# Hybrid block: state-space mixing, spatial gating, product-key experts, gated output projection

A Trainium2 kernel in Tile, and a series of changes to it. Each change is traced through the code, then its result is given.

The kernel first runs the state-space branch and the spatial gating branch and adds both projections into `hsb`. It then scores 512 tokens against product keys with VectorE top-16 searches and a softmax over each head's 16 candidates held in `gates`. Tokens 128 to 511 take a dense path: `b_step` multiplies split weight blocks on TensorE, ScalarE applies Gelu into slots of `gab` (or spills to `fard`), a one-hot matmul loop writes the gates to `gd`, and a loop over 128 blocks accumulates in `yp`. Tokens 0 to 127 take a gather path through `idx`, `dots`, `act` and `y0`. Tile derives the semaphores and slot waits from each tile's accesses, and `tc.manual_schedule()` is entered once the constant tiles of `base` are set up.

## The inputs

The reference program's inputs, by name, type and shape:

~~~text
x: float32 [1, 512, 1024]
p: float32 [1, 1, 512, 256]
ln_mix_g: float32 [1, 1024]
w_in: float32 [1, 1024, 1536]
s5_a_re: float32 [1, 32, 64]
s5_a_im: float32 [1, 32, 64]
s5_log_dt: float32 [1, 32]
s5_b_re: float32 [1, 32, 64, 16]
s5_b_im: float32 [1, 32, 64, 16]
s5_c_re: float32 [1, 32, 16, 64]
s5_c_im: float32 [1, 32, 16, 64]
s5_d: float32 [1, 512]
glu_w: float32 [1, 512, 512]
glu_b: float32 [1, 512]
sgu_ln_g: float32 [1, 512]
sgu_ln_b: float32 [1, 512]
sgu_ws: float32 [1, 4, 128, 128]
sgu_b: float32 [1, 4, 128]
out_norm_ssm: float32 [1, 512]
out_norm_sgu: float32 [1, 512]
w_out: float32 [1, 1024, 1024]
ln_ffn_g: float32 [1, 1024]
peer_wq: float32 [1, 1024, 2048]
peer_keys: float32 [1, 8, 2, 128, 128]
peer_u: float32 [1, 16384, 1024]
peer_v: float32 [1, 16384, 1024]
ple_norm_g: float32 [1, 1024]
ple_w_gate: float32 [1, 1024, 1024]
ple_w_proj: float32 [1, 256, 1024]
final_g: float32 [1024]
~~~

## The kernel

This version passes the check below. Parts that the changes do not touch are left out, as marked.

~~~python
import math
from contextlib import ExitStack, nullcontext
import concourse.bass as bass
import concourse.tile as tile
from concourse import mybir
from concourse.masks import make_identity
from concourse._compat import with_exitstack
F32 = mybir.dt.float32
F32R = mybir.dt.float32r
BF16 = mybir.dt.bfloat16
I32 = mybir.dt.int32
U32 = mybir.dt.uint32
AF = mybir.ActivationFunctionType
ALU = mybir.AluOpType
AX = mybir.AxisListType
PSUM = bass.MemoryType.PSUM
P = 128
D = 1024
T = 512
NT = T // P
ND = D // P
DS = 512
NF = DS // P
NPAIR = 16
L = 4
NJ = T // L
H = 8
K = 16
NK = 128
EPS = 1e-6
NEG = -3.0e38
MAGIC = 12582912.0
NS = 128
TD = T - NS
TC = 32
NDC = TD // TC
RG = 4
AHEAD = 40
NAHEAD = AHEAD + 2
HB = 4
NSC = 12
WB = 6
W8 = 4
BACK = "VVVV"
SCE = "VVVV"
WARM = 0
XNA = (0, 1, 2, 3)
U4S = "VVVV"
PR = {"bc": -100, "glu": 100, "pj": -250, "po": -20, "q": -200, "r": -400, "rhos": -150, "s0": 50, "tab": 150, "uw": -100, "wglu": 100, "wog": 300, "wos": 150, "x": -20}
RENG = "VVVV"
UEV = "AAAA"
LNE = "VVVV"
TG = 8
OB = 2
GBEG = 3
GEND = 8
WGE = "VVVVV"
TR = 2
W7 = "V"
SPC = 6
LASTP = slice(512, 768), slice(768, D)
SEND = 6
VPRE = 16
PRE0 = 18
PRE = 33
SPILL = 21
GPIECE = 256
FLEAD = 24
PREX = 2
PREY = 1
FAR = [AHEAD + 4 + i * (NK - 24 - AHEAD) // SPILL for i in range(SPILL)]
NPRE = AHEAD + SPILL
PREM = PRE + PREX + PREY
UORD = []
for _i in range(AHEAD):
    UORD.append(_i)
    if _i % 2 == 0 or _i < AHEAD - 4 and len(UORD) - _i - 1 < SPILL - (AHEAD - 4 - _i) // 2:
        if len(UORD) - _i - 1 < SPILL:
            UORD.append(FAR[len(UORD) - _i - 1])
UORD += [_b for _b in range(NK) if _b not in UORD]
assert sorted(UORD) == list(range(NK)) and set(UORD[:NPRE]) == set(range(AHEAD)) | set(FAR)
COLS = {}
_o = 0
# ... lines 84 to 87 left out
NCOL = _o
ROWS = {"ln_g": (0, 512), "ln_b": (512, 512), "ffn": (1024, 1024), "fin": (2048, 1024)}
NROW = 3072
NCAND = 16 + 7 * 8 + 8
@with_exitstack
def tile_hybrid_block(ctx: ExitStack, tc: tile.TileContext, x, p_t, cols_d, rows_d, w_in, s5_b, s5_c, glu_w, ws_t,
                      w_out, wq, keys_t, uv, ut, ple_wg, ple_wp, out):
    nc = tc.nc
    V, S, G, PE = nc.vector, nc.scalar, nc.gpsimd, nc.tensor
    base = ctx.enter_context(tc.tile_pool(name="base", bufs=1))
    ident = base.tile([P, P], F32, name="ident")
    make_identity(nc, ident)
    cols = base.tile([P, NCOL], F32, name="cols")
    nc.sync.dma_start(cols, cols_d)
    mhalf = base.tile([P, 16], F32, name="mhalf")
    G.memset(mhalf, -0.5)
    ones = base.tile([P, 2], F32, name="ones")
    G.memset(ones, 1.0)
    def col(name, j=0, n=1):
        o, _ = COLS[name]
        return cols[:, o + j:o + j + n]
    def row_tile(pool, name, t=None):
        o, n = ROWS[name]
        if t is None:
            t = pool.tile([P, n], F32, name="row_" + name)
        nc.sync.dma_start(t, bass.AP(tensor=rows_d.tensor, offset=rows_d.offset + o, ap=[[0, P], [1, n]]))
        return t
    def prio(name):
        return tc.high_priority(PR[name]) if PR.get(name) else nullcontext()
    small = ctx.enter_context(tc.tile_pool(name="small", bufs=4))
    ctx.enter_context(tc.manual_schedule())
    psums = ExitStack()
    psa, psb = (psums.enter_context(tc.tile_pool(name=n, bufs=4, space=PSUM)) for n in ("psa", "psb"))
    ps = psb
    def pst(name, pool=None):
        return (pool or ps).tile([P, 512], F32, name=name, tag="ps")
    def rstd_of(ss, n, inv):
        r = small.tile([P, n], F32, name="rstd", tag=f"rstd{n}")
        G.tensor_scalar(r, ss, inv, EPS, op0=ALU.mult, op1=ALU.add)
        G.tensor_tensor(r, r, mhalf[:, :n], op=ALU.pow)
        return r
    def mm3(o, lhs, rhs, start, stop):
        (lh, ll), (rh, rl) = lhs, rhs
        PE.matmul(o, lh, rh, start=start, stop=False)
        PE.matmul(o, lh, rl, start=False, stop=False)
        PE.matmul(o, ll, rh, start=False, stop=stop)
    def split_sb(hi, lo, src, eng=None, piece=GPIECE):
        S.copy(hi, src)
        if eng is not G:
            V.tensor_tensor(lo, src, hi.bitcast(F32), op=ALU.subtract)
            return
        h, l, s = (a if len(a.shape) == 2 else a.rearrange("p a b -> p (a b)") for a in (hi.bitcast(F32), lo, src))
        for o in range(0, l.shape[1], piece):
            sl = slice(o, o + piece)
            G.tensor_tensor(l[:, sl], s[:, sl], h[:, sl], op=ALU.subtract)
    def split_scaled(hi, lo, src, scale):
        S.activation(hi, src, AF.Copy, scale=scale)
        V.scalar_tensor_tensor(lo, src, scale, hi.bitcast(F32), op0=ALU.mult, op1=ALU.subtract)
    def w_load(src, nk, n):
        w = stage.tile([P, nk, n], F32, name="wstage", tag="wstage")
        nc.sync.dma_start(w, src.rearrange("(a p) n -> p a n", p=P))
        return w
    def w_split(w, pool, name, eng, tag=None, bufs=1):
        nk, n = w.shape[1], w.shape[2]
        hi = pool.tile([P, nk, n], F32R, name=name + "h", tag=(tag or name) + "h", bufs=bufs)
        lo = pool.tile([P, nk, n], F32R, name=name + "l", tag=(tag or name) + "l", bufs=bufs)
        split_sb(hi, lo, w, eng)
        return [(hi[:, a, :], lo[:, a, :]) for a in range(nk)]
    def cmul(e, o_re, o_im, ar, ai, br, bi, t1):
        e.tensor_tensor(t1, ai, bi, op=ALU.mult)
        e.tensor_tensor(o_re, ar, br, op=ALU.mult)
        e.tensor_tensor(o_re, o_re, t1, op=ALU.subtract)
        e.tensor_tensor(t1, ai, br, op=ALU.mult)
        e.tensor_tensor(o_im, ar, bi, op=ALU.mult)
        e.tensor_tensor(o_im, o_im, t1, op=ALU.add)
    dpool = ctx.enter_context(tc.tile_pool(name="dram", bufs=1, space=bass.MemoryType.DRAM))
    hs_ = ExitStack()
    hsb = hs_.enter_context(tc.tile_pool(name="hsb", bufs=1, side="right")).tile([P, NT, D], F32, name="hsb")
    front = ExitStack()
    fp = front.enter_context(tc.tile_pool(name="front", bufs=1))
    stage = front.enter_context(tc.tile_pool(name="stage", bufs=WB))
    s5 = ExitStack()
    sp = s5.enter_context(tc.tile_pool(name="s5", bufs=1, side="right"))
    fw = s5.enter_context(tc.tile_pool(name="fw", bufs=2, side="right"))
    win = ExitStack()
    wp = win.enter_context(tc.tile_pool(name="win", bufs=1))
    ysT = [fp.tile([P, T], F32, name=f"ysT{f}") for f in range(NF)]
    gu_ = fp.tile([P, NT, 512], F32, name="gu")
    gu = [gu_[:, i, :] for i in range(NT)]
    gv = [fp.tile([P, 512], F32, name=f"gv{i}") for i in range(NT)]
    u4 = sp.tile([P, NPAIR, NJ], F32, name="u4")
    b_pad = sp.tile([P, 2, NPAIR, 32], F32, name="b_pad")
    c_pad = sp.tile([P, 2, NPAIR, 32], F32, name="c_pad")
    w_proj = gu_.rearrange("p (a b) n -> p a (b n)", a=2)
    NW = 3 * ND // 2 + 2 + 2 * NF
    loads = [("z", cc) for cc in range(ND // 2)] + [("v", cc) for cc in range(ND // 2)] + [("g", 0), ("g", 2)] \
        + [("u", cc) for cc in range(ND // 2)] + [("o", c) for c in range(2 * NF)]
    WT, ORD = {}, list(loads)
    def load(n=NW):
        while loads and n and (len(ORD) - len(loads) < WB or ORD[len(ORD) - len(loads) - WB] not in WT):
            kind, c = k = loads.pop(0)
            if kind == "o":
                WT[k] = w_load(w_out[c * P:(c + 1) * P, :], 1, D)
            elif kind == "g":
                WT[k] = w_load(glu_w[c * P:(c + 2) * P, :], 2, DS)
            else:
                off = {"z": 0, "u": 512, "v": 1024}[kind]
                WT[k] = w_load(w_in[2 * c * P:(2 * c + 2) * P, off:off + 512], 2, 512)
            n -= 1
# ... lines 197 to 207 left out
    wsm = fp.tile([P, NF, P], F32, name="wsm")
    nc.sync.dma_start(wsm, ws_t)
    mt = sp.tile([P, L, 32], F32, name="mt")
    mj = sp.tile([P, NJ // NT], F32, name="mj")
    xr4 = sp.tile([P, NT, NJ // NT], F32, name="xr4")
    xr = fp.tile([P, NT], F32, name="xr")
# ... lines 214 to 221 left out
    G.tensor_tensor(xr4, mj[:, None, :].to_broadcast([P, NT, NJ // NT]), xr[:, :, None].to_broadcast([P, NT, NJ // NT]),
                    op=ALU.mult)
    pts = [pst("ptr", psa if c in XNA else psb) for c in range(ND)]
    xn = [wp.tile([P, T], F32, name=f"xn{c}") for c in range(ND)]
    for i in range(NT):
        for c in range(ND):
            PE.transpose(pts[c][:, i * P:(i + 1) * P], hsb[:, i, c * P:(c + 1) * P], ident)
    for c in range(ND):
        S.activation(xn[c], pts[c], AF.Copy, scale=col("ln_mix", c))
    class Later:
        def __init__(self):
            self.ops = []
        def __getattr__(self, name):
            return lambda *a, **k: self.ops.append((name, a, k))
        def play(self, n):
            for name, a, k in self.ops[:n]:
                getattr(V, name)(*a, **k)
            del self.ops[:n]
    def play(a, b, upto=0):
        while len(a.ops) > upto:
            a.play(1)
            b.play(1)
    pq = [P, NPAIR]
    W = V
    cnt = [0]
    def pt16(name=None):
        cnt[0] += 1
        return sp.tile(pq, F32, name=name or f"s5p{cnt[0]}")
    def g_ts(o, i, s1, s2, op0, op1=None):
        if op1 is None:
            W.tensor_scalar(o, i, s1, None, op0=op0)
        else:
            W.tensor_scalar(o, i, s1, s2, op0=op0, op1=op1)
    def g_tt(o, a, b, op):
        W.tensor_tensor(o, a, b, op=op)
    LN2H, LN2L = 0.693359375, -2.12194440e-4
    def round_(o, i):
        g_ts(o, i, MAGIC, None, ALU.add)
        g_ts(o, o, MAGIC, None, ALU.subtract)
    def exp16(src, name):
        xx, n, r, q = (sp.tile(pq, F32, name=f"e{z}", tag=f"e{z}") for z in "xnrq")
# ... lines 263 to 272 left out
        ni = sp.tile(pq, I32, name="eni", tag="eni")
        W.tensor_copy(ni, n)
        o = pt16(name)
        g_tt(o, q, ni.bitcast(F32), ALU.mult)
        return o
    lam_re, lam_im = col("a_re", 0, 16), col("a_im", 0, 16)
    dt = exp16(col("log_dt", 0, 16), "dt")
    ca, cb = Later(), Later()
    W = ca
# ... lines 282 to 284 left out
    W = cb
# ... lines 286 to 314 left out
    W = ca
    pwr = sp.tile([P, NPAIR, L], F32, name="pwr")
    pwi = sp.tile([P, NPAIR, L], F32, name="pwi")
# ... lines 318 to 326 left out
    def csquare(src):
        o = (pt16(), pt16())
        g_tt(t3, src[0], src[0], ALU.mult)
        g_tt(t4_, src[1], src[1], ALU.mult)
        W.scalar_tensor_tensor(o[1], src[0], 2.0, src[1], op0=ALU.mult, op1=ALU.mult)
        g_tt(o[0], t3, t4_, ALU.subtract)
        g_tt(t3, t3, t4_, ALU.add)
        g_tt(t3, t3, t3, ALU.mult)
        g_ts(t3, t3, -0.5, 1.5, ALU.mult, ALU.add)
        g_tt(o[0], o[0], t3, ALU.mult)
        g_tt(o[1], o[1], t3, ALU.mult)
        return o
# ... lines 339 to 352 left out
    rc = sp.tile([P, NPAIR, NJ], F32, name="rc")
    rs = sp.tile([P, NPAIR, NJ], F32, name="rs")
    G.memset(rc[:, :, 0:1], 1.0)
    G.memset(rs[:, :, 0:1], 0.0)
    def tables(e):
        tt = fw.tile([P, 3 * 4 * NJ], F32, name="tt", tag="sc", bufs=1)[:, 0:NPAIR * NJ // 2].rearrange(
            "p (a j) -> p a j", a=NPAIR)
        sq = csquare(csquare((e1c, e1s)))
        n = 1
        while n < NJ:
            cmul(e, rc[:, :, n:2 * n], rs[:, :, n:2 * n], rc[:, :, 0:n], rs[:, :, 0:n],
                 *(a[:, :, None].to_broadcast([P, NPAIR, n]) for a in sq), tt[:, :, 0:n])
            n *= 2
            if n < NJ:
                sq = csquare(sq)
    W = cb
# ... lines 369 to 372 left out
    prr, pri = (sp.tile([P, NPAIR, L - 1], F32, name=f"pr{z}") for z in "ri")
# ... lines 374 to 376 left out
    skip = sp.tile([P, NPAIR, 32], F32, name="skip")
    G.tensor_tensor(skip, ident[:, None, (L - 1) * 32:].to_broadcast([P, NPAIR, 32]),
                    col("d", 0, 16)[:, :, None].to_broadcast([P, NPAIR, 32]), op=ALU.mult)
    rhos = sp.tile([P, NPAIR, NJ], F32, name="rhos")
# ... lines 381 to 383 left out
    RR, QQ, WW, TT, PV, GG, HH = {}, {}, {}, {}, {}, {}, {}
    def s5_r(g, e):
        g4 = slice(4 * g, 4 * g + 4)
        rr, ri = (fw.tile([P, 4, L, 32], F32, name=f"rr{z}", bufs=2) for z in "ri")
        t3 = fw.tile([P, 4, L - 1, 32], F32, name="t3")
        one = lambda a: a[:, g4, None].to_broadcast([P, 4, 32])
        cmul(e, rr[:, :, 3, :], ri[:, :, 3, :], one(co_re), one(co_im), b_pad[:, 0, g4, :], b_pad[:, 1, g4, :],
             t3[:, :, 0, :])
        shp = [P, 4, L - 1, 32]
        cmul(e, rr[:, :, 0:3, :], ri[:, :, 0:3, :], prr[:, g4, :, None].to_broadcast(shp),
             pri[:, g4, :, None].to_broadcast(shp), rr[:, :, 3:4, :].to_broadcast(shp),
             ri[:, :, 3:4, :].to_broadcast(shp), t3)
        RR[g] = rr, ri
    def s5_q(g, V=V):
        g4 = slice(4 * g, 4 * g + 4)
        qr, nqi = (fw.tile([P, 4, L, 32], F32, name=f"q{z}") for z in "ri")
        tq = fw.tile([P, 4, L, 32], F32, name="tq", bufs=1)
# ... lines 401 to 409 left out
    def s5_par(g):
        rr, ri = RR.pop(g)
        flat = lambda a: a.rearrange("p t c -> p (t c)")
        t4 = fw.tile([P, 4, L, 32], F32, name="t4", bufs=3)
# ... lines 414 to 420 left out
        w4 = [fw.tile([P, 4, P], F32, name=f"w4{z}") for z in "ri"]
# ... lines 422 to 432 left out
    def s5_pv(g):
        w4 = WW.pop(g)
        pv = [pst("pv") for _ in range(2)]
        for z in range(2):
            for q in range(4):
                PE.matmul(pv[z][:, q * P:(q + 1) * P], w4[z][:, q, :], u4[:, 4 * g + q, :], start=True, stop=True)
        PV[g] = [a.rearrange("p (q j) -> p q j", q=4) for a in pv]
    def s5_scan(g):
# ... lines 441 to 443 left out
        sc = fw.tile([P, 3 * 4 * NJ], F32, name="sc", bufs=1).rearrange("p (z q j) -> p z q j", z=3, q=4)
        dre, dim_, tm = (sc[:, z] for z in range(3))
        gre, gim = (fw.tile([P, 4, NJ], F32, name=f"sg{z}", bufs=2) for z in range(2))
# ... lines 447 to 460 left out
    def s5_back(g, e):
        gre, gim = GG.pop(g)
        hre, him = (fw.tile([P, 4, NJ], F32, name=f"hs{z}", bufs=1) for z in range(2))
        tm2 = fw.tile([P, 4, NJ], F32, name="tm2", bufs=1)
        cmul(V if e == "V" else G, hre, him, rc[:, 4 * g:4 * g + 4, :], rs[:, 4 * g:4 * g + 4, :], gre, gim, tm2)
        HH[g] = hre, him
# ... lines 467 to 479 left out
    def z_mm(cc):
        w = WT.pop(("z", cc))
        for f in range(NF):
            for a in range(2):
                c = 2 * cc + a
                PE.matmul(pz[f], w[:, a, f * P:(f + 1) * P], xn[c], start=c == 0, stop=c == ND - 1)
        load()
    def u4_copy(f):
        for q in range(4):
            for t in range(L):
                S.copy(u4[32 * t:32 * t + 32, f * 4 + q, :], pz[f][32 * q:32 * q + 32, t:T:L])
    def u4_scale(f):
        uf = u4[:, 4 * f:4 * f + 4, :]
        V.tensor_tensor(uf, uf, x4[:, None, :].to_broadcast([P, 4, NJ]), op=ALU.mult)
    pjd = dpool.tile([NT, P, D], F32, name="pjd")
# ... lines 495 to 518 left out
    def fill(n):
        for _ in range(n):
            next(fill_, None)
    def norm_v(i):
        st = small.tile([P, NF, 6], F32, name="bnst")
        mv = small.tile([P, NF, 2], F32, name="bnmv")
        for h in range(NF):
            V.bn_stats(st[:, h, :], gv[i][:, h * P:(h + 1) * P])
            V.bn_aggr(mv[:, h, :], st[:, h, :])
        r = small.tile([P, NF], F32, name="lnr")
        G.tensor_scalar(r, mv[:, :, 1], 1.0, EPS, op0=ALU.mult, op1=ALU.add)
        G.tensor_tensor(r, r, mhalf[:, :NF], op=ALU.pow)
        return mv, r
    def norm_v2(i, mv, r):
        for h in range(NF):
            sl = slice(h * P, (h + 1) * P)
            V.tensor_scalar(gv[i][:, sl], gv[i][:, sl], mv[:, h, 0:1], r[:, h:h + 1], op0=ALU.subtract, op1=ALU.mult)
        V.tensor_tensor(gv[i], gv[i], ln_g, op=ALU.mult)
        V.tensor_tensor(gv[i], gv[i], ln_b, op=ALU.add)
# ... lines 538 to 540 left out
    z_mm(1)
    px = pst("px")[:, 0:P]
    PE.matmul(px, mt.rearrange("p t c -> p (t c)"), xr4.rearrange("p i j -> p (i j)"), start=True, stop=True)
    x4 = sp.tile([P, NJ], F32, name="x4")
# ... lines 545 to 554 left out
    u4_copy(0)
    cb.play(len(cb.ops) - 2)
    u4_scale(0)
    cb.play(2)
# ... lines 559 to 575 left out
    for c in (0, 2):
        w_glu += w_split(WT.pop(("g", c)), fp, f"wglu{c}", V)
        load()
    s5_back(0, "V")
# ... lines 580 to 604 left out
    rp_ = late.enter_context(tc.tile_pool(name="late", bufs=1, side="right"))
    ysp = []
    def ys_split(f):
        hi, lo = (rp_.tile([P, T], F32R, name=f"ys{z}{f}") for z in "hl")
        split_sb(hi, lo, ysT[f])
        ysp.append((hi, lo))
    wo = {}
    def wo_split(c):
        wo[c] = w_split(WT.pop(("o", c)), rp_, f"wo{c}", V)[0]
        load()
    mixs = []
    def glu_mm(fo):
        pg = pst("pg")
        for f in range(NF):
            wh, wl = w_glu[f]
            mm3(pg, (wh[:, fo * P:(fo + 1) * P], wl[:, fo * P:(fo + 1) * P]), ysp[f], f == 0, f == NF - 1)
        return pg
    def glu_gate(fo, pg):
        sg = rp_.tile([P, T], F32, name="sg", bufs=3)
        S.activation(sg, pg, AF.Sigmoid, bias=col("glu_b", fo))
        V.tensor_tensor(ysT[fo], ysT[fo], sg, op=ALU.mult)
    def glu_mix(fo):
        hi, lo = (rp_.tile([P, T], F32R, name=f"mix{z}{fo}") for z in "hl")
        split_scaled(hi, lo, ysT[fo], col("on_ssm", fo))
        mixs.append((hi, lo))
        S.activation(ysT[fo], ysT[fo], AF.Square)
    def mix_v(i):
        pm = pst("pm")
        for h in range(NF):
            PE.matmul(pm[:, h * P:(h + 1) * P], wsm[:, h, :], gv[i][:, h * P:(h + 1) * P], start=True, stop=True)
        return pm
    def mix_v2(i, pm):
        for h in range(NF):
            sl = slice(h * P, (h + 1) * P)
            V.scalar_tensor_tensor(gu[i][:, sl], pm[:, sl], col("bs", h), gu[i][:, sl], op0=ALU.add, op1=ALU.mult)
        ss = small.tile([P, 1], F32, name="ssg")
        S.activation(gv[i], gu[i], AF.Square, accum_out=ss)
        return rstd_of(ss, 1, 1.0 / DS)
    def out_mm(mix, c0, i, o):
        po = pst("po", psa)
        for c in range(NF):
            mh, ml = mix[c]
            wh, wl = wo[c0 + c]
            mm3(po, (mh[:, i * P:(i + 1) * P], ml[:, i * P:(i + 1) * P]),
                (wh[:, o * 512:(o + 1) * 512], wl[:, o * 512:(o + 1) * 512]), c == 0, c == NF - 1)
        return po
    fill(12)
    norm_v2(0, *nv[0])
# ... lines 653 to 669 left out
    mp = mid.enter_context(tc.tile_pool(name="mid", bufs=1))
    norm_v2(3, *nv[3])
    wo_split(2)
    wo_split(3)
    prs = pst("prs")
    for i in range(NT):
        for f in range(NF):
            PE.matmul(prs[:, 2 * i:2 * i + 2], ysT[f][:, i * P:(i + 1) * P], ones, start=f == 0, stop=f == NF - 1)
    rss = small.tile([P, 2 * NT], F32, name="rss")
# ... lines 679 to 686 left out
    hss = small.tile([P, 2 * NT], F32, name="hss")
    hr_ = []
    def po_s(i, o):
        hs = hsb[:, i, o * 512:(o + 1) * 512]
        V.scalar_tensor_tensor(hs, out_mm(mixs, 0, i, o), rss[:, 2 * i:2 * i + 1], hs, op0=ALU.mult, op1=ALU.add)
    def po_g(i):
        for o in range(2):
            hs = hsb[:, i, o * 512:(o + 1) * 512]
            V.tensor_tensor(hs, out_mm(mixg, NF, i, o), hs, op=ALU.add)
            S.activation(gv[o], hs, AF.Square, accum_out=hss[:, 2 * i + o:2 * i + o + 1])
        r = small.tile([P, 1], F32, name="rstd", tag="rstd1")
        V.tensor_scalar(hss[:, 2 * i:2 * i + 1], hss[:, 2 * i:2 * i + 1], 1.0 / D, EPS, op0=ALU.mult, op1=ALU.add)
        V.tensor_scalar(r, hss[:, 2 * i + 1:2 * i + 2], 1.0 / D, hss[:, 2 * i:2 * i + 1], op0=ALU.mult, op1=ALU.add)
        G.tensor_tensor(r, r, mhalf[:, :1], op=ALU.pow)
        hr_.append(r)
# ... lines 702 to 704 left out
    for k in range(1, 6):
        po_s(*divmod(k, 2))
    mixg = []
    for c in range(NF):
        pt = pst("ptr")
        for i in range(NT):
            PE.transpose(pt[:, i * P:(i + 1) * P], gu[i][:, c * P:(c + 1) * P], ident)
        hi, lo = (mp.tile([P, T], F32R, name=f"mixg{z}{c}") for z in "hl")
        split_scaled(hi, lo, pt, col("on_sgu", c))
        mixg.append((hi, lo))
    for k in range(6, 8):
        po_s(*divmod(k, 2))
    for i in range(NT):
        po_g(i)
# ... lines 719 to 722 left out
    ps = ctx.enter_context(tc.tile_pool(name="ps", bufs=6, space=PSUM, reuse_waits="tile"))
    ps2 = ctx.enter_context(tc.tile_pool(name="ps2", bufs=2, space=PSUM, reuse_waits="tile"))
    peer = ExitStack()
    hrow0 = peer.enter_context(tc.tile_pool(name="hrow0", bufs=1)).tile([P, D], F32, name="hrow0")
    ub = peer.enter_context(tc.tile_pool(name="ub", bufs=2))
    pp = peer.enter_context(tc.tile_pool(name="peer", bufs=1))
    idx = pp.tile([P, H * K], I32, name="idx")
    gates = [pp.tile([P, H * K], F32, name="gate0")]
    gab = peer.enter_context(tc.tile_pool(name="gab", bufs=1)).tile([P, NAHEAD * TD], F32, name="gab")
    hd = dpool.tile([NT, P, D], F32, name="hd")
    gd = dpool.tile([P, NK // RG, NDC, RG * TC], F32, name="gd")
    fard = dpool.tile([SPILL, P, TD], F32, name="fard")
    ret = ExitStack()
    rp = ret.enter_context(tc.tile_pool(name="ret", bufs=1))
    keyno = rp.tile([P, TG // 2, NK, 2], BF16, name="keyno")
    fr = ret.enter_context(tc.tile_pool(name="far", bufs=2))
    qs = ExitStack()
    qp = qs.enter_context(tc.tile_pool(name="qp", bufs=1))
    iota = qp.tile([P, NK], F32, name="iota")
    G.iota(iota, pattern=[[1, NK]], base=0, channel_multiplier=0, allow_small_or_imprecise_dtypes=True)
    gates += [qp.tile([P, H * K], F32, name=f"gate{i}") for i in range(1, NT)]
    i12 = [qp.tile([P, 2, H * K], F32, name=f"i12_{i}") for i in range(NT)]
    tops = [qp.tile([P, H, K], F32, name=f"tops{i}") for i in range(NT)]
    number = qp.tile([P, K, K], BF16, name="number")
    qw = qs.enter_context(tc.tile_pool(name="qw", bufs=2))
    rw = qs.enter_context(tc.tile_pool(name="retw", bufs=2))
    ga, BS, QT = {}, {}, {}
    NB = 2 * H + NK
    def b_load(n):
        if n < NB:
            BS[n] = ub.tile([P, ND, P], F32, name="ust", bufs=3)
            nc.sync.dma_start(BS[n], wq[n] if n < 2 * H else ut[UORD[n - 2 * H]])
    def b_split(n, eng=G):
        if n < NB:
            hi = ub.tile([P, ND, P], F32R, name="uh")
            lo = ub.tile([P, ND, P], F32R, name="ul")
            split_sb(hi, lo, BS[n], eng if n < 2 * H + NPRE else V)
            BS[n] = hi, lo
    CAST = {}
    def b_cast(n):
        CAST[n] = ub.tile([P, ND, P], F32R, name="uh")
        S.copy(CAST[n], BS[n])
    def b_rest(n):
        hi = CAST.pop(n)
        lo = ub.tile([P, ND, P], F32R, name="ul")
        V.tensor_tensor(lo, BS[n], hi.bitcast(F32), op=ALU.subtract)
        BS[n] = hi, lo
    def b_mm(n):
        if n >= NB:
            return
        hi, lo = BS.pop(n)
        p_ = pst("pq", ps2)
        t0 = 0 if n < 2 * H else NS
        for c in range(ND):
            mm3(p_[:, 0:T - t0], (hi[:, c, :], lo[:, c, :]), (hn[c][0][:, t0:T], hn[c][1][:, t0:T]), c == 0, c == ND - 1)
        if n < 2 * H:
            QT[n] = qw.tile([P, T], F32, name="qt")
            S.copy(QT[n], p_)
        else:
            n = UORD[n - 2 * H]
            if n in FAR:
                t = fr.tile([P, TD], F32, name="far")
                S.activation(t, p_[:, 0:TD], AF.Gelu)
                nc.sync.dma_start(fard[FAR.index(n)], t)
            else:
                ga[n] = slot(n)
                S.activation(ga[n], p_[:, 0:TD], AF.Gelu)
    def slot(n):
        z = (n - NK) % NAHEAD
        return gab[:, z * TD:(z + 1) * TD]
    def far_load(n):
        ga[n] = slot(n)
        nc.sync.dma_start(ga[n], fard[FAR.index(n)])
    def b_step(n):
        b_load(n + 3)
        if n + 1 in CAST:
            b_rest(n + 1)
        else:
            b_split(n + 1)
        b_mm(n)
        if PREM <= n + 2 - 2 * H <= NPRE:
            b_cast(n + 2)
    keys = qw.tile([P, 2 * H, NK], F32, name="keys", bufs=1)
    hrow = [hrow0, *(ub.tile([P, D], F32, name="hrow" + z, tag=z) for z in ("uh", "ul")), gab[:, D:2 * D]]
    for n in range(3):
        b_load(n)
    g_ffn = row_tile(None, "ffn", gab[:, 0:D])
    nc.sync.dma_start(keys, keys_t)
# ... lines 811 to 814 left out
    hn4 = [[pp.tile([P, 4, T], F32R, name=f"hn{z}{c}") for z in "hl"] for c in range(2)]
    hn = [[a[:, c % 4, :] for a in hn4[c // 4]] for c in range(ND)]
    b_split(0, V)
    pts = [pst("ptr", ps2 if c < 2 else ps) for c in range(ND)]
    for c, i in [(c, i) for c in range(ND) for i in range(NT - 1)] + [(c, NT - 1) for c in range(ND)]:
        PE.transpose(pts[c][:, i * P:(i + 1) * P], hrow[i][:, c * P:(c + 1) * P], ident)
    for c in range(ND):
        if c == SPC:
            b_split(1)
# ... lines 824 to 828 left out
    def top16(lists):
        lists = [(v, d, x, rw.tile([P, P], F32, name="scr", bufs=4)[:, 0:x.shape[-1]]) for v, d, x in lists]
        for v, d, x, y in lists:
            V.max(v[:, 0:8], x)
        for v, d, x, y in lists:
            V.match_replace(y, v[:, 0:8], x, NEG)
        for v, d, x, y in lists:
            V.max(v[:, 8:16], y)
        for v, d, x, y in lists:
            V.max_index(d[:, 0:8], v[:, 0:8], x)
        for v, d, x, y in lists:
            V.max_index(d[:, 8:16], v[:, 8:16], y)
    def choose(i, h0, s16, i16, between=None):
        fid = rw.tile([P, 2, HB, K], BF16, name="fid")
        V.tensor_copy(fid, i16.rearrange("p h z k -> p z h k"))
        cand = rw.tile([P, HB, NCAND], F32, name="cand")
# ... lines 845 to 850 left out
        ci = rw.tile([P, HB, K], U32, name="ci")
# ... lines 852 to 854 left out
        pos, ia, t8 = (rw.tile([P, HB, K], F32, name=n) for n in ("pos", "ia", "t8"))
        iab = rw.tile([P, 2, HB, K], BF16, name="iab")
# ... lines 857 to 868 left out
        oh = rw.tile(shp, BF16, name="oh", bufs=1)
        V.tensor_tensor(oh, number[:, None].to_broadcast(shp), flat(iab)[:, :, None, :].to_broadcast(shp), op=ALU.is_equal)
        V.tensor_tensor(oh, oh, flat(fid)[:, :, :, None].to_broadcast(shp), op=ALU.mult)
        n = K // 2
        while n > 1:
            V.tensor_tensor(oh[:, :, 0:n], oh[:, :, 0:n], oh[:, :, n:2 * n], op=ALU.add)
            n //= 2
        V.tensor_tensor(i12[i][:, :, h0 * K:(h0 + HB) * K].rearrange("p z (h k) -> p z h k", h=HB),
                        oh[:, :, 0].rearrange("p (z h) k -> p z h k", z=2), oh[:, :, 1].rearrange("p (z h) k -> p z h k", z=2),
                        op=ALU.add)
    def softmax_a(i):
        g3 = gates[i].rearrange("p (h k) -> p h k", h=H)
        V.tensor_tensor(g3, tops[i], tops[i][:, :, 0:1].to_broadcast([P, H, K]), op=ALU.subtract)
    def softmax_b(i):
        g3 = gates[i].rearrange("p (h k) -> p h k", h=H)
        zs = small.tile([P, H], F32, name="zs")
        V.tensor_reduce(zs, g3, axis=AX.X, op=ALU.add)
        V.reciprocal(zs, zs)
        V.tensor_tensor(g3, g3, zs[:, :, None].to_broadcast([P, H, K]), op=ALU.mult)
    order = list(range(NS // P, NT)) + list(range(NS // P))
    psc = {}
    b_load(3)
    b_mm(0)
    for blk in range(2 * H):
        b_step(blk + 1)
        h, b = divmod(blk, 2)
        hb = h // HB * HB
        if blk % (2 * HB) == 0:
            s16 = [rw.tile([P, HB, 2, K], F32, name=f"s16_{i}") for i in range(NT)]
            i16 = [rw.tile([P, HB, 2, K], U32, name=f"i16_{i}") for i in range(NT)]
        if b == 0:
            psc = [pst("psc") for _ in range(NT)]
        qt = QT.pop(blk)
        for i in range(NT):
            PE.matmul(psc[i][:, b * P:(b + 1) * P], qt[:, i * P:(i + 1) * P], keys[:, blk, :], start=True, stop=True)
        if b == 1:
            scs = {}
            for i in order:
                scs[i] = qw.tile([P, 2, P], F32, name="sc", bufs=NSC)
                S.copy(scs[i].rearrange("p a b -> p (a b)"), psc[i][:, 0:2 * P])
            for i in order:
                top16([(s16[i][:, h - hb, a, :], i16[i][:, h - hb, a, :], scs[i][:, a, :]) for a in range(2)])
            if hb == 0 and h == HB - 1:
                first = [(i, hb, s16[i], i16[i]) for i in order]
            elif hb:
                choose(*first.pop(0))
    done = 1
    def ahead(upto):
        nonlocal done
        while done < upto:
            b_step(2 * H + done)
            done += 1
    ahead(PRE0)
    for n, i in enumerate(order):
        choose(i, hb, s16[i], i16[i], lambda: softmax_a(i))
        ahead(PRE0 + (n + 1) * (PRE - PRE0) // NT)
    for i in order:
        S.activation(gates[i], gates[i], AF.Exp)
    ahead(PRE + PREX)
    for i in order:
        softmax_b(i)
    V.scalar_tensor_tensor(idx, i12[0][:, 0], float(NK), i12[0][:, 1], op0=ALU.mult, op1=ALU.add)
    def slots(i):
        trp = pst("trp")
        for z, src in enumerate((i12[i][:, 0], i12[i][:, 1], gates[i])):
            PE.transpose(trp[:, z * P:(z + 1) * P], src, ident)
        keyn = rp.tile([P, P // TG, 2, TG], BF16, name=f"keyn{i}")
        gpart = rp.tile([P, P // TG, 3, TG], BF16, name=f"gpart{i}")
        rest = rw.tile([P, P], F32, name="scr", bufs=4)
        g = trp[:, 2 * P:3 * P].rearrange("p (g t) -> p g t", t=TG)
        left = rest.rearrange("p (g t) -> p g t", t=TG)
        S.copy(gpart[:, :, 0], g)
        V.tensor_copy(keyn, trp[:, 0:2 * P].rearrange("p (z g t) -> p g z t", z=2, t=TG))
        V.tensor_tensor(left, g, gpart[:, :, 0], op=ALU.subtract)
        S.copy(gpart[:, :, 1], left)
        V.tensor_tensor(gpart[:, :, 2], left, gpart[:, :, 1], op=ALU.subtract)
        return keyn, gpart
    trs = {i: slots(i) for i in range(NS // P, NT)}
    qs.close()
    lp = ExitStack()
    vg = lp.enter_context(tc.tile_pool(name="vg", bufs=2, side="right"))
    VS, AS, GS, GR = {}, {}, {}, {}
    def v_load(r):
        st = vg.tile([P, D], F32, name="vst")
        nc.sync.dma_start(st, uv[r * P:(r + 1) * P, D:])
        VS[r] = st
    def g_load(r, n=NDC):
        if r % RG == 0:
            gr = vg.tile([P, NDC, RG, TC], F32, name="gread")
            nc.sync.dma_start(gr[:, 0:n].rearrange("p c r t -> p c (r t)"), gd[:, r // RG, 0:n, :])
            GR[r // RG] = gr
    gs = ExitStack()
    gw = gs.enter_context(tc.tile_pool(name="gw", bufs=2))
    steps = [(i, c, t0) for i in range(NS // P, NT) for c in range(P // TC) for t0 in range(0, TC, 4)]
    OH = {}
    def one_hots(n):
        i, c, t0 = steps[n * TG // 4]
        keyn, gpart = trs[i]
        g = (c * TC + t0) // TG
        o = gw.tile([P, 4, TG // 2, NK, 2], BF16, name="onehot", bufs=OB)
        flat = lambda a: a.rearrange("p z t r e -> p (z t) r e")
        two, three = [P, TG, NK, 2], [P, 3 * TG // 2, NK, 2]
        pairs = lambda a: a[:, g].rearrange("p z (t e) -> p (z t) e", e=2)[:, :, None, :]
        V.tensor_tensor(o[:, 2:4], keyno[:, None].to_broadcast([P, 2, TG // 2, NK, 2]), pairs(keyn).to_broadcast(two),
                        op=ALU.is_equal)
        V.tensor_tensor(flat(o[:, 0:3]), o[:, 2:3].to_broadcast([P, 3, TG // 2, NK, 2]), pairs(gpart).to_broadcast(three),
                        op=ALU.mult)
        OH[n] = o
    one_hots(0)
    ahead(PREM)
    for n, (i, c, t0) in enumerate(steps):
        gn, ga0 = n * 4 // TG, n * 4 % TG
        if ga0 == 0 and (gn + 1) * TG < 4 * len(steps):
            one_hots(gn + 1)
        if n == len(steps) - VPRE:
            v_load(0)
            v_load(1)
        if t0 == 0:
            stg = gw.tile([P, NK, TC], F32, name="stg")
        pg = pst("pgm")
        o = OH[gn]
        for a in range(4):
            for z in range(3):
                t, e = divmod(ga0 + a, 2)
                PE.matmul(pg[:, a * P:(a + 1) * P], o[:, 3, t, :, e], o[:, z, t, :, e], start=z == 0, stop=z == 2)
        S.copy(stg[:, :, t0:t0 + 4].rearrange("p r t -> p t r"), pg.rearrange("p (t r) -> p t r", t=4))
        if n == len(steps) - 1:
            V.tensor_copy(GR[0][:, NDC - 1], stg[:, 0:RG, :])
        if t0 + 4 == TC:
            nc.sync.dma_start(gd[:, :, (i * P - NS) // TC + c, :], stg.rearrange("p (a r) t -> p a (r t)", r=RG))
            if n == len(steps) - 1 - TC // 4:
                g_load(0, NDC - 1)
        ahead(PREM + (n + 1) * (NPRE - 1 - PREM) // len(steps))
    gs.close()
    ret.close()
    vb = lp.enter_context(tc.tile_pool(name="vb", bufs=2, reuse_waits="tile"))
    gp = lp.enter_context(tc.tile_pool(name="gath", bufs=3, reuse_waits="tile"))
    sg_ = lp.enter_context(tc.tile_pool(name="sparse", bufs=1, reuse_waits="tile"))
    y0 = sg_.tile([P, D], F32, name="y0", tag="y0")
    dots, act = (sg_.tile([P, H * K], F32, name=n) for n in ("dots", "act"))
    yp = [[pst("yp") for o in range(2)] for i in range(TD // P)]
    def gather(r):
        gt = gp.tile([P, 2 * D], F32, name="g")
        G.indirect_dma_start(out=gt, out_offset=None, in_=uv,
                             in_offset=bass.IndirectOffsetOnAxis(ap=idx[:, r:r + 1], axis=0))
        GS[r] = gt
    def v_split(r):
        st = VS[r]
        vh = vb.tile([P, D], F32R, name="vh")
        vl = vb.tile([P, D], F32R, name="vl")
        split_sb(vh, vl, st, V)
        VS[r] = vh, vl
    def a_gate(r):
        if r < NK:
            a3 = ga[r].rearrange("p (c t) -> p c t", c=NDC)
            V.tensor_tensor(a3, a3, GR[r // RG][:, :, r % RG, :], op=ALU.mult)
    def a_split(r):
        a_ = ga.pop(r)
        ah = vb.tile([P, TD], F32R, name="ah")
        al = vb.tile([P, TD], F32R, name="al")
        split_sb(ah, al, a_, V)
        AS[r] = ah, al
    def y_mm(r):
        ah, al = AS.pop(r)
        vh, vl = VS.pop(r)
        for i in range(TD // P):
            for o in range(2):
                sl, so = slice(i * P, (i + 1) * P), slice(o * 512, (o + 1) * 512)
                mm3(yp[i][o], (ah[:, sl], al[:, sl]), (vh[:, so], vl[:, so]), r == 0, r == NK - 1)
    def dot_step(k):
        V.scalar_tensor_tensor(GS[k][:, 0:D], GS[k][:, 0:D], 1.0, hrow0, op0=ALU.mult, op1=ALU.mult, accum_out=dots[:, k:k + 1])
    def act_step(k, n):
        S.activation(act[:, k:k + n], dots[:, k:k + n], AF.Gelu)
        V.tensor_tensor(act[:, k:k + n], act[:, k:k + n], gates[0][:, k:k + n], op=ALU.mult)
    def y_step(k):
        t = GS.pop(k)
        if k == 0:
            V.tensor_scalar(y0, t[:, D:], act[:, 0:1], None, op0=ALU.mult)
        else:
            V.scalar_tensor_tensor(y0, t[:, D:], act[:, k:k + 1], y0, op0=ALU.mult, op1=ALU.add)
    WG, PJ, hr_t = {}, {}, {}
    def wg_load(c):
        BS[NB + c] = ub.tile([P, ND, P], F32, name="ust", bufs=3).rearrange("p a b -> p (a b)")
        nc.sync.dma_start(BS[NB + c], ple_wg[c * P:(c + 1) * P, :])
    def wg_split(c, eng):
        eng = {"V": V, "G": G}[eng]
        if c < 2:
            hi, lo = (ub.tile([P, ND, P], F32R, name=z).rearrange("p a b -> p (a b)") for z in ("uh", "ul"))
        elif c == 5:
            hi = vg.tile([P, NDC * RG * TC], F32R, name="gread")[:, 0:D]
            lo = sg_.tile([P, D], F32R, name="wg5l", tag="y0")
        elif c < 5:
            g2 = gp.tile([P, 2 * D], F32R, name="g")
            hi, lo = g2[:, 0:D], g2[:, D:]
        else:
            hi, lo = (vb.tile([P, D], F32R, name=z) for z in ("vh", "vl"))
        w = BS.pop(NB + c)
        if eng is G:
            S.activation(w, w, AF.Copy, scale=col("ple", c))
# ... lines 1068 to 1071 left out
    def t_rows(i, c, pool=None):
        pt = pst("ptr", pool)
        for a in range(4):
            PE.transpose(pt[:, a * P:(a + 1) * P], hsb[:, i, (4 * c + a) * P:(4 * c + a + 1) * P], ident)
        hi, lo = (a[:, :, i * P:(i + 1) * P] for a in hn4[c])
        split_sb(hi, lo, pt.rearrange("p (a t) -> p a t", a=4))
    def t_norm(i):
        ss = small.tile([P, 1], F32, name="sst")
        junk = vg.tile([P, D], F32, name="vst")
        S.activation(junk, hsb[:, i, :], AF.Square, accum_out=ss)
        hr_t[i] = rstd_of(ss, 1, 1.0 / D)
    def t_gate(i, sl, pool=None):
        pg = pst("pg", pool)[:, 0:sl.stop - sl.start]
        for c in range(ND):
            hh, hl = hn[c]
            wh, wl = WG[c]
            mm3(pg, (hh[:, i * P:(i + 1) * P], hl[:, i * P:(i + 1) * P]), (wh[:, sl], wl[:, sl]), c == 0, c == ND - 1)
        return pg
    def pj_load(i):
        PJ[i] = ub.tile([P, ND, P], F32, name="ust", bufs=3).rearrange("p a b -> p (a b)")
        nc.sync.dma_start(PJ[i], pjd[i])
    def t_out(i, parts, pgs):
        pj, hs = PJ.pop(i), hsb[:, i, :]
        ss = small.tile([P, 4], F32, name="ssf")
        r = small.tile([P, 1], F32, name="rstd", tag="rstd1")
        for o, (sl, pg) in enumerate(zip(parts, pgs)):
            sg = vg.tile([P, D], F32, name="vst")[:, 0:sl.stop - sl.start]
# ... lines 1099 to 1102 left out
            V.tensor_tensor(pj[:, sl], hs[:, sl], hrow0[:, sl], op=ALU.mult)
            G.tensor_scalar(ss[:, o:o + 1] if o + 1 < len(parts) else r, ss[:, o:o + 1], 1.0 / D,
                            ss[:, o - 1:o] if o else EPS, op0=ALU.mult, op1=ALU.add)
        G.tensor_tensor(r, r, mhalf[:, :1], op=ALU.pow)
        for o in range(2):
# ... lines 1108 to 1112 left out
            nc.sync.dma_start(out[i * P:(i + 1) * P, sl], pj[:, sl])
    ns = [min(NK, NPRE + -(-(r + 1) * (NK - NPRE) // (NK - SEND))) for r in range(NK)]
    ks = []
    for r in range(NK):
# ... lines 1117 to 1120 left out
    kg = kd = 0
    nb = NPRE
    a_gate(0)
    a_split(0)
    v_split(0)
    a_gate(1)
    ahead(NPRE)
    for r in range(NK):
        if r + 2 < NK:
            v_load(r + 2)
        if r + 4 < NK:
            g_load(r + 4)
        if r + FLEAD in FAR:
            far_load(r + FLEAD)
        s0 = nb
        while nb < ns[r]:
            n = 2 * H + nb
            b_load(n + 3)
            if n + 3 >= NB:
                wg_load(n + 3 - NB)
            nb += 1
        while kg < min(NK, ks[r] + 2):
            gather(kg)
            kg += 1
# ... lines 1145 to 1148 left out
        for n in range(s0, nb):
            assert UORD[n] - NAHEAD < r
            b_split(2 * H + n + 1)
            b_mm(2 * H + n)
        k0 = kd
        while kd < ks[r]:
            dot_step(kd)
            kd += 1
# ... lines 1157 to 1172 left out
        if j == TR:
            t_rows(0, 0, ps2)
            t_rows(0, 1, ps2)
        if j == TR + 1:
            t_norm(0)
# ... lines 1178 to 1191 left out
    halves = [slice(0, 512), slice(512, D)]
    pgs = [t_gate(0, halves[0], ps2)]
    for i in range(1, NT):
        for c in range(2):
            t_rows(i, c)
        if i == 1:
            pgs.append(t_gate(0, halves[1], ps2))
    for i in range(1, NT):
        t_norm(i)
# ... lines 1201 to 1207 left out
_INS = ["x", "p_t", "cols", "rows", "w_in", "s5_b", "s5_c", "glu_w", "ws_t", "w_out", "wq", "keys_t", "uv", "ut", "ple_wg",
        "ple_wp"]
def _layout(i):
    import numpy as np
    z = {k: np.asarray(v) for k, v in i.items()}
    def colw(a):
        return a.reshape(-1, P).T
    def state(a):
        return a.reshape(NPAIR, 2, 64).transpose(1, 2, 0).reshape(P, NPAIR)
    o = {"x": z["x"][0], "p_t": z["p"][0, 0].T}
    d4 = np.broadcast_to(z["s5_d"][0].reshape(NPAIR, 32).T[None], (L, 32, NPAIR)).reshape(P, NPAIR)
# ... lines 1219 to 1224 left out
    def pad(re, im):
        a = np.zeros((2, 64, 2, NPAIR, 2, 16), re.dtype)
        for k, m in enumerate((re, im)):
            m = m.reshape(NPAIR, 2, 64, 16)
            for g in range(2):
                a[g, :, k, :, g, :] = m[:, g].transpose(1, 0, 2)
        return a.reshape(P, 2, NPAIR, 32)
# ... lines 1232 to 1243 left out
def kernel(**inputs):
# ... lines 1245 to 1252 left out
    for name in _INS:
        a = lay[name]
        arrays[f"in_{name}"] = a
        args.append(nc.dram_tensor(f"in_{name}", a.shape, _mybir.dt.from_np(a.dtype), kind="ExternalInput").ap())
    args.append(nc.dram_tensor("out_0", (T, D), F32, kind="ExternalOutput").ap())
# ... lines 1258 to 1262 left out
~~~

## The check

Each version is built for the chip and then run in the instruction-level simulator with its race detector on. The run must end, and the outputs must be finite and agree with the reference within bounds. A version can fail by a data race (a PSUM bank conflict among them), a semaphore race, a deadlock, NaN or inf, wrong values, a read of memory that it has not written, or a refusal by the build. The simulator fills memory that was never written with NaN and refuses most reads of bytes that still belong to an earlier tile. Tile gives a tile its slot at its first write; tiles of one tag take their slots in the order in which the code first writes them, while other ready work may be reordered; a deadlock over slots is found when the kernel is built.

## Change 1, to the kernel above

~~~diff
--- before.py
+++ after.py
@@ -983,6 +983,8 @@
         if n == len(steps) - VPRE:
             v_load(0)
             v_load(1)
+        if n == len(steps) - 2:
+            g_load(0, NDC - 1)
         if t0 == 0:
             stg = gw.tile([P, NK, TC], F32, name="stg")
         pg = pst("pgm")
~~~

The change adds a second call of g_load(0, NDC - 1), placed two steps before the end of the steps loop, and keeps the earlier call. Two things are to be checked: whether the two gread slots of vg can serve the extra tile and every later g_load, and whether the tile that GR[0] names when a_gate(0) reads it holds all NDC chunks.

`len(steps)` is 96, so the kept call runs at n = 87, just after chunk 10 is sent to `gd`, and the new one at the top of n = 94. Tag `gread` has two slots. The first tile has one accessor, its own DMA, because `GR[0]` is rebound before anything reads it. At r = 0 the tile of `g_load(4)` takes that slot, which the one DMA frees. At r = 4 `g_load(8)` takes the slot of `GR[0]`, and every later `GR[k]` that of `GR[k-2]`. These are the owner and successor pairs of the kernel above, with the two slots exchanged, so the extra tile adds no wait on a reader.

The second DMA fills chunks 0 to 10 of its tile from `gd`. Chunk 10 was written at n = 87, and Tile makes the later DMA wait for that write. At n = 95 `V.tensor_copy(GR[0][:, NDC - 1], stg[:, 0:RG, :])` writes chunk 11 into the rebound tile, after `S.copy` has filled `stg`. `a_gate(0)` follows the loop and reads twelve written chunks.

Verdict: it passes the check.

Result: the version passed the check.

## Change 2, on top of change 1

~~~diff
--- before.py
+++ after.py
@@ -63,11 +63,12 @@
 VPRE = 16
 PRE0 = 18
 PRE = 33
-SPILL = 21
+SPILL = 24
 GPIECE = 256
 FLEAD = 24
-PREX = 2
+PREX = 3
 PREY = 1
+HOLD = 2
 FAR = [AHEAD + 4 + i * (NK - 24 - AHEAD) // SPILL for i in range(SPILL)]
 NPRE = AHEAD + SPILL
 PREM = PRE + PREX + PREY
@@ -767,14 +768,20 @@
         lo = ub.tile([P, ND, P], F32R, name="ul")
         V.tensor_tensor(lo, BS[n], hi.bitcast(F32), op=ALU.subtract)
         BS[n] = hi, lo
-    def b_mm(n):
+    PQ = {}
+    def b_mm(n, c0=0, c1=ND):
         if n >= NB:
             return
-        hi, lo = BS.pop(n)
-        p_ = pst("pq", ps2)
+        if c0 == 0:
+            PQ[n] = pst("pq", ps2)
+        hi, lo = BS[n]
+        p_ = PQ[n]
         t0 = 0 if n < 2 * H else NS
-        for c in range(ND):
+        for c in range(c0, c1):
             mm3(p_[:, 0:T - t0], (hi[:, c, :], lo[:, c, :]), (hn[c][0][:, t0:T], hn[c][1][:, t0:T]), c == 0, c == ND - 1)
+        if c1 < ND:
+            return
+        del BS[n], PQ[n]
         if n < 2 * H:
             QT[n] = qw.tile([P, T], F32, name="qt")
             S.copy(QT[n], p_)
@@ -925,7 +932,7 @@
     for i in order:
         S.activation(gates[i], gates[i], AF.Exp)
     ahead(PRE + PREX)
-    for i in order:
+    for i in order[:-1]:
         softmax_b(i)
     V.scalar_tensor_tensor(idx, i12[0][:, 0], float(NK), i12[0][:, 1], op0=ALU.mult, op1=ALU.add)
     def slots(i):
@@ -976,6 +983,21 @@
         OH[n] = o
     one_hots(0)
     ahead(PREM)
+    quarter = 4 * PREM
+    def quarters(upto):
+        nonlocal quarter, done
+        while quarter < upto:
+            b, q = divmod(quarter, 4)
+            n = 2 * H + b
+            if q == 0:
+                b_load(n + 3)
+            if q == HOLD:
+                b_rest(n + 1)
+            b_mm(n, 2 * q, 2 * q + 2)
+            if q == 3:
+                b_cast(n + 2)
+                done += 1
+            quarter += 1
     for n, (i, c, t0) in enumerate(steps):
         gn, ga0 = n * 4 // TG, n * 4 % TG
         if ga0 == 0 and (gn + 1) * TG < 4 * len(steps):
@@ -998,9 +1020,8 @@
             V.tensor_copy(GR[0][:, NDC - 1], stg[:, 0:RG, :])
         if t0 + 4 == TC:
             nc.sync.dma_start(gd[:, :, (i * P - NS) // TC + c, :], stg.rearrange("p (a r) t -> p a (r t)", r=RG))
-            if n == len(steps) - 1 - TC // 4:
-                g_load(0, NDC - 1)
-        ahead(PREM + (n + 1) * (NPRE - 1 - PREM) // len(steps))
+        quarters(4 * PREM + (n + 1) * 4 * (NPRE - 1 - PREM) // len(steps))
+    softmax_b(order[-1])
     gs.close()
     ret.close()
     vb = lp.enter_context(tc.tile_pool(name="vb", bufs=2, reuse_waits="tile"))
~~~

The change raises SPILL and PREX, issues the matmuls of each block stepped in the steps loop in four parts through quarters, drops the earlier g_load, and moves softmax_b(order[-1]) behind the steps loop. Two things are to be checked: whether every b_rest, b_mm and b_cast in quarters finds its CAST and BS entry with uh and ul slots free, and whether gates[0] stays allocated and is normalised before act_step reads it.

`PREM` is 37. Counting positions behind `2 * H`, `ahead(PREM)` ends with `b_rest` of 37, `b_mm` of 36 and `b_cast` of 38. For position b, quarter 0 loads b+3, quarter 2 calls `b_rest` on b+1, and quarter 3 ends the matmuls of b and casts b+2. The `ust` tile of b had its last read in quarter 2 of b-1 (for 37, in `ahead(PREM)`), so the three slots hold b+1, b+2 and b+3. The cast of b+2 takes the `uh` slot of b after its last matmul; `b_rest` takes the `ul` slot of b-1. The loop ends at quarter 4 * 63 with 64 in `CAST` and `done` = 63, so `ahead(NPRE)` runs one step and finds both entries.

`order` is [1, 2, 3, 0]. `order[:-1]` normalises tiles 1 to 3 before `slots(i)` transposes them. `gates[0]` comes from `pp`, which `qs.close()` does not close, and `small` stays open for `zs`. `softmax_b(order[-1])` stands before the block loop, and the next reader of `gates[0]` in the printed code is `act_step`, which needs the `dots` that `dot_step` writes in that loop.

Verdict: it passes the check.

Result: the version passed the check.

## Change 3, on top of change 2

~~~diff
--- before.py
+++ after.py
@@ -932,7 +932,7 @@
     for i in order:
         S.activation(gates[i], gates[i], AF.Exp)
     ahead(PRE + PREX)
-    for i in order[:-1]:
+    for i in order:
         softmax_b(i)
     V.scalar_tensor_tensor(idx, i12[0][:, 0], float(NK), i12[0][:, 1], op0=ALU.mult, op1=ALU.add)
     def slots(i):
~~~

The change lets the loop before the idx computation call softmax_b for every entry of order, while the later softmax_b(order[-1]) stays. Two things are to be checked: whether gates[0] still holds the reference's weights, within bounds, after softmax_b has run on it twice, and whether gates[0] and a zs slot of small are still available for the call after qs.close().

`order` is [1, 2, 3, 0], so the early loop now divides `gates[0]` by its sum and `softmax_b(order[-1])` does so again. `softmax_b` reduces 16 weights per head into `zs`, takes the reciprocal and multiplies. After the first call each group of 16 sums to 1 apart from fp32 rounding. The second call therefore finds `zs` within about 1e-6 of 1 and multiplies by a factor that close to 1. Normalising is idempotent up to that rounding, so `gates[0]` keeps the reference's weights. Tiles 1 to 3 are normalised once, before `slots(i)` reads them.

`gates = [pp.tile([P, H * K], F32, name="gate0")]` puts tile 0 in `pp`, under `peer`; of the gates tiles, only `gate1` to `gate3` live in `qp`, which `qs.close()` ends. `zs` belongs to `small`, opened on `ctx` with four buffers. The four early calls fill the four slots. The fifth takes the slot of the first call, whose last reader is that call's own `V.tensor_tensor`, long before on the same engine. The fifth call stands before the block loop, whose `dot_step` writes the `dots` that `act_step` needs before it reads `gates[0]`.

Verdict: it passes the check.

Result: the version passed the check.

## Change 4, on top of change 2

~~~diff
--- before.py
+++ after.py
@@ -1020,8 +1020,9 @@
             V.tensor_copy(GR[0][:, NDC - 1], stg[:, 0:RG, :])
         if t0 + 4 == TC:
             nc.sync.dma_start(gd[:, :, (i * P - NS) // TC + c, :], stg.rearrange("p (a r) t -> p a (r t)", r=RG))
-        quarters(4 * PREM + (n + 1) * 4 * (NPRE - 1 - PREM) // len(steps))
-    softmax_b(order[-1])
+            if n == len(steps) - 1 - TC // 4:
+                g_load(0, NDC - 1)
+        ahead(PREM + (n + 1) * (NPRE - 1 - PREM) // len(steps))
     gs.close()
     ret.close()
     vb = lp.enter_context(tc.tile_pool(name="vb", bufs=2, reuse_waits="tile"))
~~~

The change replaces the quarters call in the steps loop by ahead, restores the earlier g_load(0, NDC - 1) beside the later one, and removes softmax_b(order[-1]). Two things are to be checked: whether GR[0] names a gread tile with all NDC chunks when a_gate(0) reads it, and whether every gates tile is divided by its sum before its first reader.

`len(steps)` is 96. The restored `g_load(0, NDC - 1)` runs at n = 87 behind the DMA of chunk 10; the other runs at n = 94 and rebinds `GR[0]` to the second `gread` slot. That tile receives chunks 0 to 10 from `gd`, and at n = 95 `V.tensor_copy` adds chunk 11. `a_gate(0)` finds all 12 chunks, so this place holds.

`order` is [1, 2, 3, 0]. `S.activation(gates[i], gates[i], AF.Exp)` runs for all four tiles, but the loop over `order[:-1]` calls `softmax_b` for 1, 2 and 3 only. The call that served tile 0, `softmax_b(order[-1])`, is removed here, and no other stands between the exponential and the block loop. `slots(i)` reads tiles 1 to 3, already divided.

`act_step` reads `gates[0][:, k:k + n]` as raw exponentials and multiplies `act` by them. `softmax_a` subtracts the entry at index 0, whose exponential is 1, and the 15 others are positive, so each head's weights sum to more than 1. `y_step` scales the gathered rows by `act` into `y0`. The outputs of tokens 0 to 127 are finite but wrongly weighted.

Verdict: it gives wrong values.

Result: the version gave wrong values.

~~~text
output 0 (1, 512, 1024): relative error 3.475e-01 (under 2e-2 is asked for); farthest at (0, 85, 35): 2.017815113067627 for -1.7130948305130005
~~~

## Change 5, to the kernel above

~~~diff
--- before.py
+++ after.py
@@ -63,11 +63,12 @@
 VPRE = 16
 PRE0 = 18
 PRE = 33
-SPILL = 21
+SPILL = 24
 GPIECE = 256
 FLEAD = 24
-PREX = 2
+PREX = 3
 PREY = 1
+HOLD = 2
 FAR = [AHEAD + 4 + i * (NK - 24 - AHEAD) // SPILL for i in range(SPILL)]
 NPRE = AHEAD + SPILL
 PREM = PRE + PREX + PREY
~~~

The change raises SPILL from 21 to 24 and PREX from 2 to 3, and defines a constant HOLD. Two things are to be checked: whether the first NPRE entries of the recomputed UORD are exactly the first AHEAD blocks and all of FAR, and whether each gab slot's earlier block has been consumed before b_mm or far_load writes that slot.

`FAR` becomes 44 + i * 64 // 24, which is 24 distinct blocks from 44 to 105, and `NPRE` is 64. In the loop for `UORD`, every `_i` from 0 to 12 also appends a `FAR` entry, which makes 13. From 13 on the odd test fails (13 < 13, 14 < 14 and so on), and the even values 14 to 34 append 11 more. The 24 are then used up, and the bound `< SPILL` stops 36 and 38. The loop leaves 40 + 24 = 64 entries, exactly the set that the `assert` names.

`z = (n - NK) % NAHEAD` gives block n the slot of block n - 42. Of the blocks, only 0 to 39 enter `gab` before the block loop, in 40 different slots; `FAR` blocks go to `fard`. Remaining block number m is issued at r = 122 * m // 64: 40 and 41 have no predecessor, 42 comes at r = 3 over block 0, 106 at r = 80 over block 64. `assert UORD[n] - NAHEAD < r` holds throughout. `far_load(r + FLEAD)` overwrites block r - 18. Each occupant belongs to an earlier iteration, and Tile puts the write behind its readers.

Verdict: it passes the check.

Result: the version passed the check.

## Change 6, on top of change 2

~~~diff
--- before.py
+++ after.py
@@ -1022,6 +1022,7 @@
             nc.sync.dma_start(gd[:, :, (i * P - NS) // TC + c, :], stg.rearrange("p (a r) t -> p a (r t)", r=RG))
         quarters(4 * PREM + (n + 1) * 4 * (NPRE - 1 - PREM) // len(steps))
     softmax_b(order[-1])
+    V.scalar_tensor_tensor(idx, i12[0][:, 0], float(NK), i12[0][:, 1], op0=ALU.mult, op1=ALU.add)
     gs.close()
     ret.close()
     vb = lp.enter_context(tc.tile_pool(name="vb", bufs=2, reuse_waits="tile"))
~~~

The change computes idx from i12[0] a second time, after the steps loop and softmax_b(order[-1]). Two things are to be checked: whether i12[0] still owns its bytes at the new instruction, which stands after qs.close(), and whether every gather reads idx only after the second write, with the same values as the first.

`i12` is allocated from `qp`, which `qs.close()` ends before `gw` opens. `ret` stays open below and `vg` is on the right side, so `gw` starts where `qp` started. `qp` holds 8704 bytes per partition and `gw` 48 KiB (two `onehot` of 8192, two `stg` of 16384), so `gw` covers `i12[0]`. Those bytes are released only after the last accessor of `i12[0]`, which is now the new VectorE instruction behind the steps loop.

Under `tc.manual_schedule()` VectorE follows the written order. `one_hots(0)`, the first write in `gw`, waits for that release, while the releasing read stands behind it on the same engine. `b_rest` of position 37 (behind `2 * H`), called in `ahead(PREM)`, is also stuck behind `one_hots(0)`. So the `ust` tiles of 37, 38 and 39 keep all three slots, and at n = 0 `quarters` issues the load of position 40, which needs a fourth. The circle is closed and nothing proceeds.

The second place is never reached: `gather` is called only in the block loop, and both writes of `idx` use the same expression.

Verdict: it deadlocks.

Result: the version deadlocked.

~~~text
DeadlockException: Deadlock detected!
Tile ust_4953 (needed by I-4954, InstDMACopy from kernel.py::755) is waiting for a slot of tag 'ust' (without tag= or offset=, a tile's tag is its name) of pool 'ub' (bufs=3); all of that tag's slots are held by ust_4768, ust_4805, ust_4903.
If the tiles on a line above must be live at the same time, raise bufs= for their tag or give some of them another tag.
  line 1282, in kernel: with _tile.TileContext(nc) as tc:
~~~
